# A change to a kernel

A Trainium2 kernel in Tile. Each change is traced through the code before it is run; then its result is given, and at the end why.

## The inputs

From the reference program:

~~~python
D_MODEL = 1024
BATCH = 1
SEQ = 1024
DEPTH = 2
HEAD_DIM = 64
N_A_LAYERS = DEPTH // 2
N_B_LAYERS = DEPTH - N_A_LAYERS
MEM_LEN = 256
MEM_HEADS = 4
MEM_W = MEM_HEADS * HEAD_DIM
CONV_W = D_MODEL - MEM_W
CONV_K = 31
NSA_HEADS = (D_MODEL - MEM_W) // HEAD_DIM
NSA_W = NSA_HEADS * HEAD_DIM
NSA_KV_GROUPS = 2
HEADS_PER_GROUP = NSA_HEADS // NSA_KV_GROUPS
CMP_L = 32
CMP_STRIDE = 16
CMP_HID = 256
SEL_L = 64
N_SEL = 16
WIN = 512
Q_BLOCK = 128
D_FF = 4 * D_MODEL
KV_W = 6 * NSA_KV_GROUPS * HEAD_DIM
A_IN_W = 2 * CONV_W + MEM_W
B_IN_W = NSA_W + MEM_W + 3 * NSA_HEADS
kernel_name = 'yoco_conformer_nsa_hybrid'
_drawn_inputs = setup_inputs
def setup_inputs(seed: int = 0) -> dict:
    key = jax.random.key(seed)
    ks = iter(jax.random.split(key, 32))
    def w(shape, fan_in):
        return jax.random.normal(next(ks), shape, jnp.float32) * fan_in ** -0.5
    def gain(shape):
        return 1.0 + 0.1 * jax.random.normal(next(ks), shape, jnp.float32)
    def bias(shape):
        return 0.01 * jax.random.normal(next(ks), shape, jnp.float32)
    return {
        'x': jax.random.normal(next(ks), (BATCH, SEQ, D_MODEL), jnp.float32),
        'mem': jax.random.normal(next(ks), (BATCH, MEM_LEN, D_MODEL), jnp.float32),
        'norm_mix_g': gain((DEPTH, D_MODEL)),
        'norm_mlp_g': gain((DEPTH, D_MODEL)),
        'mem_norm_g': gain((D_MODEL,)),
        'w_mem_kv': w((DEPTH, D_MODEL, 2 * MEM_W), D_MODEL),
        'mem_q_norm_g': gain((DEPTH, HEAD_DIM)),
        'mem_k_norm_g': gain((DEPTH, HEAD_DIM)),
        'w_out': w((DEPTH, D_MODEL, D_MODEL), D_MODEL),
        'w_mlp_in': w((DEPTH, D_MODEL, D_FF), D_MODEL),
        'w_mlp_out': w((DEPTH, D_FF, D_MODEL), D_FF),
        'a_w_in': w((N_A_LAYERS, D_MODEL, A_IN_W), D_MODEL),
        'a_b_glu': bias((N_A_LAYERS, 2 * CONV_W)),
        'a_dw': w((N_A_LAYERS, CONV_K, CONV_W), CONV_K),
        'a_dw_b': bias((N_A_LAYERS, CONV_W)),
        'a_ln_g': gain((N_A_LAYERS, CONV_W)),
        'a_ln_b': bias((N_A_LAYERS, CONV_W)),
        'b_w_in': w((N_B_LAYERS, D_MODEL, B_IN_W), D_MODEL),
        'b_gate_b': bias((N_B_LAYERS, 3 * NSA_HEADS)),
        'b_q_norm_g': gain((N_B_LAYERS, HEAD_DIM)),
        'kv_norm_g': gain((D_MODEL,)),
        'w_kv': w((D_MODEL, KV_W), D_MODEL),
        'k_norm_g': gain((3, HEAD_DIM)),
        'cmp_pe_k': 0.1 * jax.random.normal(next(ks), (CMP_L, HEAD_DIM), jnp.float32),
        'cmp_pe_v': 0.1 * jax.random.normal(next(ks), (CMP_L, HEAD_DIM), jnp.float32),
        'cmp_w1_k': w((CMP_L * HEAD_DIM, CMP_HID), CMP_L * HEAD_DIM),
        'cmp_w2_k': w((CMP_HID, HEAD_DIM), CMP_HID),
        'cmp_w1_v': w((CMP_L * HEAD_DIM, CMP_HID), CMP_L * HEAD_DIM),
        'cmp_w2_v': w((CMP_HID, HEAD_DIM), CMP_HID),
    }
def setup_inputs(seed=0):
    import zlib
    import numpy as np
    out = dict(_drawn_inputs(seed))
    spreads = {}
    factors = {'mem_norm_g': 6.467,
     'mem_q_norm_g': 8.0,
     'mem_k_norm_g': 8.0,
     'a_b_glu': 8.0,
     'a_dw_b': 5.399,
     'a_ln_b': 8.0,
     'b_gate_b': 28.633,
     'b_q_norm_g': 8.0,
     'kv_norm_g': 3.464,
     'k_norm_g': 8.0,
     'cmp_pe_k': 8.0,
     'cmp_pe_v': 3.608}
    for name, (base, spread) in spreads.items():
        noise = np.random.default_rng([zlib.crc32(name.encode()), seed]).standard_normal(out[name].shape)
        drawn = base * np.exp(spread * noise) if base else spread * noise
        out[name] = __import__('jax').numpy.asarray(drawn.astype(out[name].dtype))
    for name, factor in factors.items():
        out[name] = (out[name] * factor).astype(out[name].dtype)
    return out
~~~

## The kernel

This version passes the check below. Parts that the changes do not touch are left out, as marked.

~~~python
import heapq
from contextlib import ExitStack
import concourse.bass as bass
import concourse.tile as tile
from concourse import mybir
from concourse.masks import make_identity
F32 = mybir.dt.float32
F32R = mybir.dt.float32r
I32 = mybir.dt.int32
AF = mybir.ActivationFunctionType
ALU = mybir.AluOpType
AX = mybir.AxisListType
MIXORD1 = (0, 1, 2, 3, 6, 7, 4, 5)
NHID = 6
NRAW, NHL, NRAWA, NHLA, NPT = 3, 5, 3, 4, 3
NDVE, NDVEB, MAPOS = 22, 31, 1
NRM = 1
ZP, LOP = 0, (1, 3, 5)
WG = 2
MIXORD = (4, 5, 6, 7, 0, 1, 2, 3)
MIXORD0 = (0, 1, 2, 3, 4, 5, 6, 7)
# ... lines 22 to 28 stand in the diff
NEG = -1e30
C_MIX0, C_MIX1, C_MLP0, C_MLP1, C_KV, C_MEM = 0, 8, 16, 24, 32, 40
C_BGLU, C_LNG, C_LNB, C_PEK, C_PEV, C_DWB = 48, 60, 66, 72, 88, 104
NCOLS = 110
R_MK, R_KN, R_GB = 0, 128, 320
NROWS, NQ = 356, 192
class K:
    def __init__(self):
        self.now = 0.0
        self.queue = []
        self.seq = 0
        self.running = False
    def pe(self, ns):
        self.now += ns
        if not self.running:
            self.run(self.now)
    def run(self, until):
        self.running = True
        while self.queue and self.queue[0][0] <= until:
            t, _, gen = heapq.heappop(self.queue)
            self.now = max(self.now, t)
            wait = next(gen, None)
            if wait is not None:
# ... lines 52 to 56 left out
    def flush(self):
        self.run(float("inf"))
def mm3(k, ps, terms):
    nc = k.nc
    n = len(terms)
    for i, (lh, ll, rh, rl) in enumerate(terms):
        nc.tensor.matmul(ps, lhsT=lh, rhs=rh, start=(i == 0), stop=False)
        nc.tensor.matmul(ps, lhsT=lh, rhs=rl, start=False, stop=False)
        nc.tensor.matmul(ps, lhsT=ll, rhs=rh, start=False, stop=(i == n - 1))
    return 3 * n * ps.shape[-1] / 2.4
def split(nc, hi, lo, src, eng=None):
    return (nc.scalar.activation(hi, src, AF.Copy),
            (eng or nc.vector).tensor_tensor(lo, src, hi.bitcast(F32), op=ALU.subtract))
def rsqrt(nc, r, m, t):
    nc.vector.tensor_scalar(r.bitcast(I32), m.bitcast(I32), -0.5, 1597463007.0, op0=ALU.mult, op1=ALU.add)
    for _ in range(3):
# ... lines 73 to 75 left out
def weight(k, src, scales=None, pool=None, raw=None):
    nc = k.nc
    n = src.shape[-1]
    if raw is None:
        raw = k.wpool.tile([P, 512], F32, tag="raw", name="raw", bufs=k.nraw)
        nc.sync.dma_start(raw[:, :n], src)
    hl = (pool or k.wpool).tile([P, 2, 512], F32R, tag="hl", name="hl", bufs=4 if pool else k.nhl)
    if scales is None:
        nc.scalar.activation(hl[:, 0, :n], raw[:, :n], AF.Copy)
        k.last_lo = k.lo_eng.tensor_tensor(hl[:, 1, :n], raw[:, :n], hl[:, 0, :n].bitcast(F32), op=ALU.subtract)
    else:
        w = n // len(scales)
        for i, g in enumerate(scales):
            s = slice(i * w, (i + 1) * w)
            nc.scalar.activation(hl[:, 0, s], raw[:, s], AF.Copy, scale=g)
            nc.vector.scalar_tensor_tensor(hl[:, 1, s], raw[:, s], g, hl[:, 0, s].bitcast(F32),
                                           op0=ALU.mult, op1=ALU.subtract)
    return hl[:, :, :n]
def weights(k, src, n, pool=None):
    out = []
    for a in range(0, src.shape[-1], 512):
        hl = weight(k, src[:, a:a + 512], pool=pool)
        out += [hl[:, :, j:j + n] for j in range(0, hl.shape[-1], n)]
    return out
def sq_add(k, acc, xk, first, eng=None):
# ... lines 101 to 103 left out
    else:
        sq = k.tmp.tile([P, HF], F32, tag="sq", name="sq", bufs=2)
        nc.scalar.activation(sq, xk, AF.Square)
        (eng or nc.gpsimd).tensor_tensor(acc, acc, sq, op=ALU.add)
def col_stats(k, parts, n, eps, ps=None):
    nc = k.nc
    if ps is None:
        ps = k.psum.tile([P, HF], F32, tag=k.tag, name="ps_n", bufs=k.nps)
# ... lines 112 to 131 left out
    for kt in range(KT):
        h = k.tmp.tile([P, HF], F32, tag="sq", name="h", bufs=2)
# ... lines 134 to 142 left out
    sq = pool.tile([P, nh * 64], F32, tag="hsq", name="hsq", bufs=1)[:n]
# ... lines 144 to 161 left out
    ps = k.psum.tile([P, HF], F32, tag=k.tag, name="ps_dk", bufs=k.nps)[:, :nh * n].rearrange("p (h t) -> p h t", h=nh)
# ... lines 163 to 177 left out
def mem_kv(k, mp, zp, kv0, kv1, kvd, room):
# ... lines 179 to 181 left out
        raw = mp.tile([P, 1024], F32, tag="mraw", name="mraw", bufs=2)
        nc.sync.dma_start(raw, k.i["memT"][i])
        for j in range(2):
            t = k.hid.tile([P, 2, 2, 256], F32R, tag="hid", name="mh", bufs=4)
# ... lines 186 to 198 left out
    ms, rm, t2 = (zp.tile([P, 2], F32, name=n) for n in ("ms", "rm", "t2"))
    def product(l):
        pss = [k.psum.tile([P, HF], F32, tag="mm", name="ps_mkv", bufs=4) for _ in range(2)]
        for kt in range(KT):
            at = slice(kt % 2 * 512, kt % 2 * 512 + 512)
            hl = weight(k, k.i["w_mem_kv"][l, kt // 2][:, at], raw=raws[kt // 2][:, at] if l == 0 else None)
            for tt in range(2):
                ah = mh[kt][:, 0, tt * P:(tt + 1) * P]
                al = mh[kt][:, 1, tt * P:(tt + 1) * P]
                nc.tensor.matmul(pss[tt], lhsT=ah, rhs=hl[:, 0], start=(kt == 0), stop=False)
                nc.tensor.matmul(pss[tt], lhsT=ah, rhs=hl[:, 1], start=False, stop=False)
                nc.tensor.matmul(pss[tt], lhsT=al, rhs=hl[:, 0], start=False, stop=(kt == KT - 1))
        k.pe(10400)
        return pss
    def put(l, tt, ps, KS, V):
        kv = zp.tile([P, HF], F32, tag="kv", name="kv", bufs=2)
        nc.scalar.activation(kv, ps, AF.Copy, scale=rm[:, tt:tt + 1])
# ... lines 216 to 222 left out
        raw = mp.tile([P, 1024], F32, tag="mraw", name="mraw", bufs=2)
        nc.sync.dma_start(raw, k.i["mem"][i])
        nc.scalar.activation(raw, raw, AF.Square, accum_out=ms[:, i:i + 1])
# ... lines 226 to 232 left out
    KS, V = kv1()
# ... lines 234 to 241 left out
    pss = [k.psum.tile([P, HF], F32, tag="mm", name="ps_tok", bufs=4) for _ in range(2)]
    for c in range(4):
        cs = slice(c * P, c * P + P)
        ps = pss[c // 2][:, c % 2 * 256:c % 2 * 256 + 256]
# ... lines 246 to 248 left out
def mem_attention(k, mp, q, kv, bufs, dst, tag):
    nc = k.nc
    KS, V = kv
    b1, b2, b3, b4 = bufs
    def bank(name):
        return k.psum.tile([P, HF], F32, tag=tag, name=name, bufs=3 if tag == "s" else 4)
    def values(h, cp, pt):
        T = bank("ps_t").rearrange("p (k c t) -> p k c t", k=2, c=2)
        for kt in range(2):
            for c in range(2):
                nc.tensor.transpose(T[:, kt, c], pt[:, c, kt * P:(kt + 1) * P], k.ident)
        PT = []
        for kt in range(2):
            PT.append(mp.tile([P, 2, 256], F32R, tag="acc", name="PT", bufs=b3))
# ... lines 263 to 266 left out
        for kt in range(2):
            nc.tensor.matmul(O, lhsT=V[:, kt, h], rhs=PT[kt][:, 0], start=(kt == 0), stop=False)
            nc.tensor.matmul(O, lhsT=V[:, kt, h], rhs=PT[kt][:, 1], start=False, stop=(kt == 1))
        ev = mp.tile([64, 2, 256], F32, tag="sq", name="ev", bufs=2)
# ... lines 271 to 300 left out
    yield 6000
def load_mix(k, act, src, kts, pool=None, tag="raw", bufs=2):
    for kt in kts:
        if pool is None:
            raw = act[kt][:, 1].bitcast(F32)
        else:
            raw = pool.tile([P, HF], F32, tag=tag, name="mix", bufs=bufs)
        k.nc.sync.dma_start(raw, src[:, kt])
        split(k.nc, act[kt][:, 0], act[kt][:, 1], raw)
def w_out(k, l, mix, x, resid, order):
    nc = k.nc
    acc = k.tmp.tile([P, HF], F32, tag="acc", name="acc", bufs=2)
    for o in range(0, KT, WG):
        rs, ps = [], []
        for i in range(WG):
            rs.append(k.tmp.tile([P, HF], F32, tag="a", name="rs", bufs=2))
            nc.sync.dma_start(rs[i], resid[:, o + i])
            ps.append(k.psum.tile([P, HF], F32, tag=k.tag, name="ps_wo", bufs=k.nps))
        for g, kts in ((order[0] // 4, order[:4]), (order[4] // 4, order[4:])):
            w = [weights(k, k.i["w_out"][l, o + i][:, 512 * g:512 * g + 512], P) for i in range(WG)]
            for kt in kts:
                for i in range(WG):
                    wh, wl = (w[i][kt % 4][:, x] for x in range(2))
                    nc.tensor.matmul(ps[i], lhsT=wh, rhs=mix[kt][:, 0], start=kt == order[0], stop=False)
                    nc.tensor.matmul(ps[i], lhsT=wh, rhs=mix[kt][:, 1], start=False, stop=False)
                    nc.tensor.matmul(ps[i], lhsT=wl, rhs=mix[kt][:, 0], start=False, stop=kt == order[-1])
        for i in range(WG):
            nc.vector.tensor_add(x[o + i], ps[i], rs[i])
            sq_add(k, acc, x[o + i], o + i == 0, nc.vector if o + i > 5 else None)
        k.pe(24 * WG * HF / 2.4)
    for o in range(KT):
        a, g = mix[order[o]], k.cols[:, (C_MLP0, C_MLP1)[l] + o:][:, 0:1]
        nc.scalar.activation(a[:, 0], x[o], AF.Copy, scale=g)
        nc.vector.scalar_tensor_tensor(a[:, 1], x[o], g, a[:, 0].bitcast(F32), op0=ALU.mult, op1=ALU.subtract)
    return inv_rms(k, acc)
def inv_rms(k, acc):
    ps = k.psum.tile([P, HF], F32, tag=k.tag, name="ps_n", bufs=k.nps)
    d = col_stats(k, [acc], 1024, 1e-6, ps)
    yield None
# ... lines 340 to 391 stand in the diff
    for j in range(2):
        ps = k.psum.tile([P, HF], F32, tag=k.tag, name="ps_i", bufs=k.nps)
        for g in range(2):
            w = weights(k, k.i["w_mlp_in"][l, 2 * c + j][:, 512 * g:512 * g + 512], P)
            for kt in range(4 * g, 4 * g + 4):
                wh, wl = (w[kt % 4][:, x] for x in range(2))
# ... lines 398 to 534 stand in the diff
    acc = k.psum.tile([P, HF], F32, tag="ca", name="ca", bufs=1)
    for lag in range(31):
        src, w = v[:, 32 - lag:32 - lag + HF], taps[:, i, lag:lag + 1]
        if lag == 0:
            nc.vector.tensor_scalar(acc, src, w, k.cols[:, C_DWB + i:C_DWB + i + 1], op0=ALU.mult, op1=ALU.add)
        elif lag < nd:
            nc.vector.scalar_tensor_tensor(out if lag == 30 else acc, src, w, acc, op0=ALU.mult, op1=ALU.add)
        elif lag == nd:
            more = pool.tile([P, HF], F32, tag="cmore", name="cmore", bufs=1)
            nc.scalar.activation(more, src, AF.Copy, scale=w)
        else:
            pr = pool.tile([P, HF], F32, tag="cprod", name="cprod", bufs=2)
            nc.scalar.activation(pr, src, AF.Copy, scale=w)
            nc.gpsimd.tensor_tensor(more, more, pr, op=ALU.add)
    if more is not None:
        nc.vector.tensor_add(out, acc, more)
    if i == 0:
        nc.gpsimd.tensor_copy(csum, out)
    else:
        nc.gpsimd.tensor_tensor(csum, csum, out, op=ALU.add)
def layer0(k, act, later, finish, dst, kvd, m0d, room, act_b):
    nc, tc = k.nc, k.tc
    h = act
    with ExitStack() as left:
        lp = left.enter_context(tc.tile_pool(name="mkv0", bufs=1, side="left"))
        kv = (lp.tile([P, 4, 256], F32R, name="KS0"), lp.tile([P, 2, 4, P], F32R, name="V0"))
        ep = left.enter_context(tc.tile_pool(name="early", bufs=1, side="left"))
        zp = left.enter_context(tc.tile_pool(name="mkvz", bufs=1, side="left"))
        mqp = left.enter_context(tc.tile_pool(name="mq0", bufs=1, side="left"))
        def half(i, hf, w, v):
            a = ep.tile([P, HF], F32, tag="glu", name="glu", bufs=1)
            for part in range(2):
                ps = k.psum.tile([P, HF], F32, tag="s", name="ps_a", bufs=3)
                k.pe(mm3(k, ps, [(w[part][kt][:, 0], w[part][kt][:, 1], h[hf][kt][:, 0], h[hf][kt][:, 1]) for kt in range(KT)]))
                nc.scalar.activation((a, ps)[part], ps, (AF.Identity, AF.Tanh)[part],
                                     bias=k.bgh[:, 6 * part + i:6 * part + i + 1], scale=0.5)
            nc.vector.scalar_tensor_tensor(v, ps, 1.0, a, op0=ALU.add, op1=ALU.mult)
        def first(i, pr):
            ws[i] = [weights(k, k.i["a_w"][part * 6 + i], P, pr if part and i else None) for part in range(2)]
            vA = ep.tile([P, 32 + HF], F32, tag="vA", name="vA", bufs=3)
            nc.gpsimd.memset(vA[:, 0:32], 0.0)
            half(i, 0, ws[i], vA[:, 32:])
            return vA
        ws = {}
        with tc.tile_pool(name="xfront", bufs=1, side="right") as xp:
            def load(hf):
                x, acc = [], [xp.tile([P, HF], F32, tag="facc", name="facc", bufs=4) for _ in range(2)]
                for kt in range(KT):
                    x.append(xp.tile([P, HF], F32, tag="x", name="x", bufs=15))
# ... lines 584 to 587 left out
                    sq = xp.tile([P, HF], F32, tag="fsq", name="fsq", bufs=2)
# ... lines 589 to 610 left out
        vB, cvs, csum, taps = later()
        pr = left.enter_context(tc.tile_pool(name="pair", bufs=1, side="right"))
# ... lines 613 to 616 left out
        k.lo_eng = nc.gpsimd
# ... lines 618 to 654 left out
    ps = k.psum.tile([P, HF], F32, tag=k.tag, name="ps_mu", bufs=k.nps)
    nc.tensor.matmul(ps, lhsT=k.ones, rhs=csum, start=True, stop=True)
    acc = csum
# ... lines 658 to 663 left out
        t = csum if n == 0 else k.tmp.tile([P, HF], F32, tag="acc" if n == 3 else "a", name="csq", bufs=2)
        if n == 3:
            acc = t
        mark = nc.scalar.activation(t, c, AF.Square)
# ... lines 668 to 673 left out
    k.marks = [mark] if early else []
# ... lines 675 to 678 left out
        z = k.tmp.tile([P, HF], F32, tag="sq", name="z", bufs=2)
# ... lines 680 to 692 left out
    kt = 0
    for src in srcs:
        parts = src.shape[-1] // n
        hl = weight(k, src, [k.cols[:, scol + kt + j:scol + kt + j + 1] for j in range(parts)])
# ... lines 697 to 717 left out
    for cs, ps in pss:
# ... lines 719 to 734 left out
        kt = 2 * s
# ... lines 736 to 772 left out
    ps = k.psum.tile([P, HF], F32, tag="b", name="ps_c", bufs=2)[:, :256]
    for q in range(8):
        hl = weight(k, k.i["cmp_w1"][which, q])
# ... lines 776 to 789 left out
    nc.scalar.activation(u, u, AF.Copy, scale=0.5)
# ... lines 791 to 804 left out
    steps = compress(k, cp, pss[0], hf, 0, tail, B, scr)
# ... lines 806 to 812 left out
    ps = k.psum.tile([P, HF], F32, tag="b", name="ps_c2", bufs=2)[0:64, 0:64]
    for j in range(2):
        nc.tensor.matmul(ps, lhsT=hT[:, j], rhs=w2[:, 0, j], start=(j == 0), stop=(j == 1))
# ... lines 816 to 820 left out
    ps = k.psum.tile([P, HF], F32, tag="b", name="ps_dc", bufs=2)[:, 0:64]
# ... lines 822 to 831 left out
        hd = cp.tile([P, 2, 2, 64], F32, tag="kn", name="hd")
# ... lines 833 to 838 left out
        ps = k.psum.tile([P, HF], F32, tag="b", name="ps_c3", bufs=2)[:, 0:64]
# ... lines 840 to 868 left out
        ps = k.psum.tile([P, HF], F32, tag="a", name="ps_dk", bufs=4)
# ... lines 870 to 875 left out
def nsa_masks(k, edge, cm):
    nc = k.nc
    z = edge[:, P:2 * P]
    nc.gpsimd.memset(edge[:, P:4 * P], 0.0)
    nc.gpsimd.affine_select(edge[:, 0:P], z, [[1, P]], compare_op=ALU.is_ge, fill=NEG, base=-1, channel_multiplier=-1)
    nc.gpsimd.affine_select(edge[:, 4 * P:], z, [[-1, P]], compare_op=ALU.is_ge, fill=NEG, base=0, channel_multiplier=1)
    nc.gpsimd.memset(cm, NEG)
    for c in range(8):
        if c < 4:
            nc.gpsimd.affine_select(cm[:, c, 0:31], z[:, :31], [[-16, 31]], compare_op=ALU.is_ge, fill=NEG,
                                    base=128 * c - 31, channel_multiplier=1)
        else:
            nc.gpsimd.memset(cm[:, c, 0:31], 0.0)
            nc.gpsimd.affine_select(cm[:, c, 32:64], z[:, :32], [[-16, 32]], compare_op=ALU.is_ge, fill=NEG,
                                    base=128 * c - 527, channel_multiplier=1)
def nsa(k, pool, psum, hf, q, mq, gate, KcS, Vc, masks, Kd, Vd, kvd, pslot, mem_dst, out):
# ... lines 892 to 895 left out
    ring = [0]
# ... lines 897 to 900 left out
        return psum.tile([P, HF], F32, tag="c", name="ps_s", bufs=k.nc_)
# ... lines 902 to 931 left out
        last = KS[:, win0 + c * P:win0 + c * P + P + 64]
# ... lines 933 to 1009 left out
    def values(blocks, twice, dst):
        O = psum.tile([P, HF], F32, tag="o", name="ps_o", bufs=1)[:, :256]
        first = True
        for x in range(0, len(blocks), 2):
# ... lines 1014 to 1020 left out
            PT = pool.tile([P, 2, 512], F32R, tag="PT", name="PT", bufs=NPT)
# ... lines 1022 to 1040 left out
    def units():
        KS = pool.tile([P, 4, 256], F32R, tag="KS", name="KSm", bufs=1)
# ... lines 1043 to 1048 left out
        for g in range(2):
            KS = pool.tile([P, 2 * 1024 + 64], F32R, tag="KS", name="KS", bufs=1)
# ... lines 1051 to 1058 left out
    todo = units()
# ... lines 1060 to 1070 left out
def attention(k, hf, x, acc, act, slot, pslot, gate, KcS, Vc, hTA, tail, masks, mixd, kvd, Kd, Vd):
    nc, tc, ins = k.nc, k.tc, k.i
    h = act
    with tc.tile_pool(name=f"psa{hf}", bufs=1, space=bass.MemoryType.PSUM) as k.psum, \
            tc.tile_pool(name=f"lay2{hf}", bufs=1, side="right") as lay, \
            tc.tile_pool(name=f"wa{hf}", bufs=1, side="right") as k.wpool:
        lay.tile([P, 40], F32, name="lay2")
        with tc.tile_pool(name=f"na{hf}", bufs=1, side="right") as k.tmp:
            k.start(norm_steps(k, h, x, [acc], None))
            k.flush()
        with tc.tile_pool(name=f"pa{hf}", bufs=1, side="right") as cp:
# ... lines 1082 to 1101 left out
    with tc.tile_pool(name=f"lay4{hf}", bufs=1, side="right") as lay, \
            tc.tile_pool(name=f"nsa{hf}", bufs=1, side="right") as pool, \
# ... lines 1104 to 1106 left out
def build(tc, ins, out):
# ... lines 1108 to 1110 left out
    k.nraw, k.nhl, k.tag, k.lo_eng = NRAW, NHL, "mm", nc.vector
    def pool(es, name, side="left"):
        return es.enter_context(tc.tile_pool(name=name, bufs=1, side=side))
    def lay(es, size, name, side="left"):
        if size:
            pool(es, name, side).tile([P, size // 4], F32, name=name)
    def psum_pool(name):
        return tc.tile_pool(name=name, bufs=1, space=bass.MemoryType.PSUM)
    with ExitStack() as es:
        cp = pool(es, "const")
        dram = es.enter_context(tc.tile_pool(name="scr", bufs=1, space=bass.MemoryType.DRAM))
# ... lines 1122 to 1124 left out
        k.ident = cp.tile([P, P], F32, name="ident")
# ... lines 1126 to 1133 left out
        xs = dram.tile([2, P, KT, HF], F32, name="xs")
        mixd = dram.tile([2, P, KT, HF], F32, name="mixd")
# ... lines 1136 to 1138 left out
        k.wpool = pool(es, "w")
        k.hid = pool(es, "hid")
        k.tmp = pool(es, "tmp")
        k.rpool = k.tmp
        lay(es, 704, "lay0")
        ap = pool(es, "act")
        def act_tiles(hf):
            return [ap.tile([P, 2, HF], F32R, tag=f"act{hf}{kt}", name=f"act{hf}{kt}", bufs=1) for kt in range(KT)]
        def slots(p, name):
            return lambda j, shape, dtype, nm: p.tile(shape, dtype, tag=f"{name}{j}", name=nm, bufs=1)
        pslot = [slots(ap, f"act{hf}") for hf in range(2)]
        act = [act_tiles(0), []]
        rest, cv = ExitStack(), ExitStack()
# ... lines 1152 to 1154 left out
        def later():
            rp = pool(rest, "vB", "right")
            kept.append([rp.tile([P, 32 + HF], F32, name=f"vB{i}") for i in range(6)])
            kept.extend(conv_out(0))
            kept.append(rp.tile([P, 6, 31], F32, name="taps"))
            return kept
        kept = []
        k.nps = 4
        psA = ExitStack()
        k.psum = psA.enter_context(psum_pool("ps0"))
        kl = K()
        kl.__dict__.update({n: v for n, v in k.__dict__.items() if n not in ("now", "queue", "seq", "running")})
        kl.tag, kl.nps = "s", 3
        def finish_conv(hf, cvs, csum):
            steps = conv_norm(kl, act[hf], cvs, csum, hf == 0, [i for i in (MIXORD0, MIXORD)[hf] if i < 6])
            next(steps)
            yield
            if hf == 0:
                next(steps, None)
            load_mix(k, act[hf], mixd[hf], (6, 7), kl.tmp, "a", 2)
            next(steps, None)
            yield kl.marks
        m0d = dram.tile([P, 3072], F32, name="m0d")
        layer0(k, act, later, lambda *a: finish_conv(0, *a), mem_dst(mixd, 0), kvd, m0d,
               lambda i: pslot[1](4 + i, [P, 2 * HF], F32, "mkvw"), lambda: act_tiles(1))
        vB, cvs, csum, taps = kept
        late = pool(es, "late")
        gate = late.tile([P, 8, 36], F32, name="gate")
        KcS = [late.tile([P, 2, 64], F32R, name=f"KcS{v}") for v in range(2)]
        Vc = [late.tile([P, 2, P], F32R, name=f"Vc{v}") for v in range(2)]
        hTA = late.tile([P, 2, 64], F32, name="hTA")
        tail = late.tile([P, 4, 8], F32, name="tail")
        masks = (late.tile([P, 5 * P], F32, name="edge"), late.tile([P, 8, 64], F32, name="cm"))
        lay(es, 768, "lay1")
        xp = pool(es, "x")
        xslot = [slots(xp, f"x{hf}") for hf in range(2)]
        def x_tiles(hf):
            ts = [xslot[hf](j, [P, 2, HF], F32, f"x{hf}{j}") for j in range(4)]
            return [ts[kt // 2][:, kt % 2] for kt in range(KT)]
        x = [x_tiles(0)]
        def acc_tile(kk):
            return kk.tmp.tile([P, HF], F32, tag="acc", name="acc", bufs=2)
        k.lo_eng = nc.gpsimd
        def out0(hf):
            return w_out(k, 0, act[hf], x[hf], ins["x"][hf], (MIXORD0, MIXORD)[hf])
        def after0(hf, acc):
            def after(o):
                if o == 0:
                    acc.append(acc_tile(k))
                nc.sync.dma_start(xs[hf, :, o], x[hf][o])
                sq_add(k, acc[0], x[hf][o], o == 0)
            return after
        ka = K()
        ka.nc, ka.tc, ka.i = nc, tc, ins
        ka.cols, ka.rows, ka.ident, ka.ones = k.cols, k.rows, k.ident, k.ones
        ka.mqg, ka.kng = k.mqg, k.kng
# ... lines 1211 to 1217 stand in the diff
        nc.sync.dma_start(mq, m0d[:, 0:1024].rearrange("p (a h f) -> p a h f", a=2, h=4))
# ... lines 1219 to 1266 stand in the diff
    c = np.ascontiguousarray
    def kin(w):
        n = w.shape[1] // 128
        return c(w.reshape(8, 128, n, 128).transpose(2, 1, 0, 3).reshape(n, 128, 1024))
    def ktok(w, per):
        n = w.shape[1]
        return c(w.reshape(-1, per, 128, n).transpose(0, 2, 1, 3).reshape(-1, 128, per * n))
    def col(v):
        return v.reshape(-1, 128).T
    L = 2
    a_w = g["a_w_in"][0]
    b_w = g["b_w_in"][0]
    w_kv = g["w_kv"]
# ... lines 1280 to 1288 left out
    return {
        "cols": c(cols), "rows": c(rows),
        "x": c(x.reshape(2, 512, 8, 128).transpose(0, 3, 2, 1)),
        "taps": c(g["a_dw"][0][::-1].reshape(31, 6, 128).transpose(2, 1, 0).reshape(128, 186)),
        "memT": ktok(c(mem.T), 4), "mem": c(mem.reshape(2, 128, 1024)),
        "w_mem_kv": np.stack([ktok(g["w_mem_kv"][l], 2) for l in range(L)]),
        "w_out": np.stack([kin(g["w_out"][l]) for l in range(L)]),
        "w_mlp_in": np.stack([kin(g["w_mlp_in"][l]) for l in range(L)]),
        "w_mlp_out": c(g["w_mlp_out"].reshape(L, 32, 128, 1024)),
# ... lines 1298 to 1304 left out
def kernel(**inputs):
# ... lines 1306 to 1309 left out
    arrays, ins = {}, {}
    for name, a in pack(inputs).items():
        arrays[f"in_{name}_dram"] = a
        ins[name] = nc.dram_tensor(f"in_{name}_dram", a.shape, mybir.dt.from_np(a.dtype), kind="ExternalInput").ap()
# ... lines 1314 to 1319 left out
~~~

## The check

Each version is built for the chip and then run in the instruction-level simulator with its race detector on. The run must end, and the outputs must be finite and agree with the reference within bounds. A version can fail by a data race, a semaphore race, a deadlock, NaN or inf, wrong values, a read of memory that it has not written, or a refusal by the build. The simulator fills memory that was never written with NaN and refuses most reads of bytes that still belong to an earlier tile. Tile gives a tile its slot at its first write; tiles of one tag take their slots in the order in which the code first writes them, while other ready work may be reordered; a deadlock over slots is found when the kernel is built.

## Change 1, to the kernel above

~~~diff
--- before.py
+++ after.py
@@ -22,7 +22,8 @@
 SUBP = (0, 2)
 ORDER = "B0A1M0X0B1A2A3B2A4B3A5B4B5F0M1Z0G0N1"
 MQB = 2
-MB = (1, 2)
+MB = (2, 4)
+PLAIN = 4
 P = 128
 KT = 8
 HF = 512
@@ -340,52 +341,6 @@
     r = k.rpool.tile([P, HF], F32, tag="diag", name="r", bufs=1)
     k.nc.scalar.activation(r, col_bcast(k, d, ps), AF.Copy)
     yield r
-def mlp(k, l, x, act, rms, after, order):
-    nc = k.nc
-    h = [act[kt] for kt in order]
-    NC = 16
-    marks, r = [], []
-    def proj_in(c):
-        hs = []
-        both = c == 0 and k.nps == 4
-        for js in ((0, 1),) if both else ((0,), (1,)):
-            ps = [k.psum.tile([P, HF], F32, tag=k.tag, name="ps_i", bufs=k.nps) for _ in js]
-            for g in range(2):
-                w = [weights(k, k.i["w_mlp_in"][l, 2 * c + j][:, 512 * g:512 * g + 512], P) for j in js]
-                for kt in range(4 * g, 4 * g + 4):
-                    for p_, w_ in zip(ps, w):
-                        wh, wl = (w_[kt % 4][:, x] for x in range(2))
-                        nc.tensor.matmul(p_, lhsT=wh, rhs=h[kt][:, 0], start=kt == 0, stop=False)
-                        nc.tensor.matmul(p_, lhsT=wh, rhs=h[kt][:, 1], start=False, stop=False)
-                        nc.tensor.matmul(p_, lhsT=wl, rhs=h[kt][:, 0], start=False, stop=kt == KT - 1)
-                if c == 0 and (both or js[0] == 0 and g):
-                    r.extend([next(rms)] if both else rms)
-            for p_ in ps:
-                hs.append(k.hid.tile([P, 2, HF], F32R, tag="hid", name="hid", bufs=4))
-                a = k.tmp.tile([P, HF], F32, tag="a", name="a", bufs=2)
-                nc.vector.scalar_tensor_tensor(a, p_, 0.0, r[1], op0=ALU.max, op1=ALU.mult)
-                nc.scalar.activation(a, a, AF.Square)
-                _, m = split(nc, hs[-1][:, 0], hs[-1][:, 1], a)
-            k.pe(24 * len(js) * HF / 2.4)
-        marks.append((m, k.last_lo))
-        return hs
-    def proj_out(c, hs, last):
-        for oh in range(2):
-            ws = [weights(k, k.i["w_mlp_out"][l, 2 * c + j][:, oh * 512:oh * 512 + 512], P) for j in range(2)]
-            for i in range(4):
-                o = 4 * oh + i
-                ps = k.psum.tile([P, HF], F32, tag=k.tag, name="ps_mo", bufs=k.nps)
-                t = mm3(k, ps, [(ws[j][i][:, 0], ws[j][i][:, 1], hs[j][:, 0], hs[j][:, 1]) for j in range(2)])
-                nc.vector.tensor_add(x[o], x[o], ps)
-                if last:
-                    after(o)
-                k.pe(t)
-    cur = proj_in(0)
-    for c in range(NC):
-        nxt = proj_in(c + 1) if c + 1 < NC else None
-        proj_out(c, cur, c == NC - 1)
-        cur = nxt
-    return marks
 def hidden(k, l, c, act, order, r, rms, dst):
     nc = k.nc
     h = [act[kt] for kt in order]
@@ -398,137 +353,183 @@
                 nc.tensor.matmul(ps, lhsT=wh, rhs=h[kt][:, 0], start=kt == 0, stop=False)
                 nc.tensor.matmul(ps, lhsT=wh, rhs=h[kt][:, 1], start=False, stop=False)
                 nc.tensor.matmul(ps, lhsT=wl, rhs=h[kt][:, 0], start=False, stop=kt == KT - 1)
-            if c == j == 0 and g:
+            if g and not r:
                 r.extend(rms)
         a = dst(j)
         nc.vector.scalar_tensor_tensor(a, ps, 0.0, r[1], op0=ALU.max, op1=ALU.mult)
         nc.scalar.activation(a, a, AF.Square)
         k.pe(24 * HF / 2.4)
         yield j, a
-def mlp_seven(k, l, x, act, rms0, second, hd, slot, psum, orders, after, more):
-    nc, G = k.nc, 2
-    n16 = 16 // G
-    add, sub = ALU.add, ALU.subtract
-    def wout(c, j, oh):
-        return k.i["w_mlp_out"][l, 2 * c + j][:, oh * 512:oh * 512 + 512]
-    count = [0]
-    def leaf():
-        count[0] += 1
-        n = count[0] % NHID
-        p, b = (k.hid, 4) if n < 4 else (more, NHID - 4)
+class Seven:
+    G = 2
+    def __init__(self, k, l, x, act, orders, p1, more, slot, hd, cut):
+        self.k, self.l, self.x, self.act, self.orders = k, l, x, act, orders
+        self.p1, self.more, self.slot, self.hd, self.cut = p1, more, slot, hd, cut
+        self.count, self.r, self.marks, self.ring, self.first = 0, ([], []), [], {"b": 0, "w": 0}, True
+    def wout(self, c, j, oh):
+        return self.k.i["w_mlp_out"][self.l, 2 * c + j][:, oh * 512:oh * 512 + 512]
+    def leaf(self):
+        self.count += 1
+        n = self.count % NHID
+        p, b = (self.k.hid, 4) if n < 4 else (self.more, NHID - 4)
         return p.tile([P, 2, HF], F32R, tag="hid", name="leaf", bufs=b)
-    r = []
-    p1 = [k.tmp.tile([P, HF], F32, tag="acc" if i < 2 else "sq", name="p1", bufs=2) for i in range(4)]
-    def first(g):
+    def hiddens(self, cs, hf, rms):
+        k, nc = self.k, self.k.nc
         hs = []
-        for c in range(G * g, G * g + G):
-            for j, a in hidden(k, l, c, act[0], orders[0], r, rms0,
+        for c in cs:
+            for j, a in hidden(k, self.l, c, self.act[hf], self.orders[hf], self.r[hf], rms,
                                lambda j: k.tmp.tile([P, HF], F32, tag="a", name="a", bufs=2)):
-                nc.sync.dma_start(hd[c, j], a)
-                hs.append(leaf())
-                split(nc, hs[-1][:, 0], hs[-1][:, 1], a)
+                if c in self.cut:
+                    nc.sync.dma_start(self.hd[c, j], a)
+                hs.append(self.leaf())
+                _, m = split(nc, hs[-1][:, 0], hs[-1][:, 1], a)
+                self.marks.append((m, k.last_lo))
                 yield hs
-    def early(g, hs):
-        for j in range(2):
-            ws = [weights(k, wout(G * g + y, j, 0), P) for y in range(G)]
-            for i in range(4):
-                ps = k.psum.tile([P, HF], F32, tag=k.tag, name="ps_mo", bufs=k.nps)
-                t = mm3(k, ps, [(ws[y][i][:, 0], ws[y][i][:, 1], hs[2 * y + j][:, 0], hs[2 * y + j][:, 1]) for y in range(G)])
-                if j:
-                    nc.vector.tensor_add(x[0][i], x[0][i], ps)
-                elif g == 0:
-                    nc.scalar.activation(p1[i], ps, AF.Copy)
-                else:
-                    nc.vector.tensor_add(p1[i], p1[i], ps)
-                k.pe(t)
-            yield None
-    def steps():
-        todo = [first(g) for g in range(n16)]
+    def product(self, cs, hs, oh, js, into):
+        k, nc = self.k, self.k.nc
+        ws = [(weights(k, self.wout(c, j, oh), P), hs[2 * y + j]) for y, c in enumerate(cs) for j in js]
+        for i in range(4):
+            ps = k.psum.tile([P, HF], F32, tag=k.tag, name="ps_mo", bufs=k.nps)
+            t = mm3(k, ps, [(w[i][:, 0], w[i][:, 1], h[:, 0], h[:, 1]) for w, h in ws])
+            into(i, ps)
+            k.pe(t)
+    def outs(self, cs, hf, hs, after=None):
+        nc, x = self.k.nc, self.x
+        def add(oh):
+            def into(i, ps):
+                o = 4 * oh + i
+                nc.vector.tensor_add(x[hf][o], x[hf][o], ps)
+                if after:
+                    after(o)
+            return into
+        def sum1(i, ps):
+            if self.first:
+                nc.scalar.activation(self.p1[i], ps, AF.Copy)
+            else:
+                nc.vector.tensor_add(self.p1[i], self.p1[i], ps)
+        if cs[0] in self.cut:
+            self.product(cs, hs, 0, (0,), sum1)
+            self.first = False
+            yield
+            self.product(cs, hs, 0, (1,), add(0))
+        else:
+            self.product(cs, hs, 0, (0, 1), add(0))
+            yield
+            self.product(cs, hs, 1, (0, 1), add(1))
+        yield
+    def plain(self, groups, hf, rms, after=None):
+        ahead = NHID - 2 * self.G
+        todo = [self.hiddens(cs, hf, rms) for cs in groups]
         for hs in todo[0]:
             yield
-        for g in range(n16):
-            if g + 1 < n16:
-                for _ in range(NHID - 2 * G):
-                    nxt = next(todo[g + 1])
+        for n, cs in enumerate(groups):
+            last = n + 1 == len(groups)
+            if not last:
+                for _ in range(ahead):
+                    nxt = next(todo[n + 1])
                     yield
-            yield from early(g, hs)
-            if g + 1 < n16:
-                for nxt in todo[g + 1]:
+            yield from self.outs(cs, hf, hs, after if last else None)
+            if not last:
+                for nxt in todo[n + 1]:
                     yield
                 hs = nxt
-    todo = steps()
-    for _ in range(3 * G * n16 - 2):
-        next(todo)
-    rms1 = second()
-    list(todo)
-    with k.tc.tile_pool(name="st", bufs=1, side="right") as pool:
-        ring = {"b": 0, "w": 0}
-        def tile(tag, bufs):
-            return pool.tile([P, HF], F32, tag=tag, name=tag, bufs=bufs)
-        r = []
-        def pairs(g):
-            out = []
-            for c in range(G * g, G * g + G):
-                t = slot(4 + ring["b"] % 4, [P, 2, HF], F32, "b2")
-                ring["b"] += 1
-                for _ in hidden(k, l, c, act[1], orders[1], r, rms1, lambda j: t[:, j]):
-                    pass
-                out.append(t)
-            return out
-        def late(g, b2):
-            cs = range(G * g, G * g + G)
-            ops = []
-            for c, t in zip(cs, b2):
-                b11, b21 = (tile("b1", 6) for _ in range(2))
-                for j, b in enumerate((b11, b21)):
-                    nc.sync.dma_start(b, hd[c, j])
-                a11, a12, a21, a22 = (tile("wr", 11) for _ in range(4))
-                for a, (j, oh) in ((a21, (0, 1)), (a22, (1, 1)), (a11, (0, 0)), (a12, (1, 0))):
-                    nc.sync.dma_start(a, wout(c, j, oh))
-                b12, b22 = t[:, 0], t[:, 1]
-                s1, t2 = tile("ws", 3), tile("bt", 3)
-                sv, te = nc.gpsimd.tensor_tensor, nc.vector.tensor_tensor
-                te(b11, b12, b11, op=sub)
-                te(t2, b22, b11, op=sub)
-                sv(s1, a21, a22, op=add)
-                sv(a21, a11, a21, op=sub)
-                sv(a11, s1, a11, op=sub)
-                te(b12, b22, b12, op=sub)
-                te(b21, b21, t2, op=sub)
-                sv(a12, a12, a11, op=sub)
-                ops.append({6: (a11, t2), 7: (a21, b12), 4: (a22, b21), 5: (s1, b11), 3: (a12, b22)})
-            last = g == n16 - 1
-            for chain in (((6, 1, 0), (7, 1, 4), (4, 0, 4)), ((5, 1, 4), (3, 1, 0))):
-                ps = [psum.tile([P, HF], F32, tag="mm", name="ps_mo", bufs=6) for _ in range(4)]
-                for z, (p, hf, o) in enumerate(chain):
-                    ws, bs = [], []
-                    for op in ops:
-                        ws.append(slot(ring["w"] % 4, [P, 2, HF], F32R, "wl"))
-                        ring["w"] += 1
-                        split(nc, ws[-1][:, 0], ws[-1][:, 1], op[p][0], nc.gpsimd)
-                        bs.append(leaf())
-                        split(nc, bs[-1][:, 0], bs[-1][:, 1], op[p][1])
-                    for i in range(4):
-                        m = slice(i * P, i * P + P)
-                        for y in range(G):
-                            for q, (u, v) in enumerate(((0, 0), (0, 1), (1, 0))):
-                                nc.tensor.matmul(ps[i], lhsT=ws[y][:, u, m], rhs=bs[y][:, v], start=z + y + q == 0,
-                                                 stop=y == G - 1 and q == 2, skip_group_check=z > 0)
-                        nc.vector.tensor_add(x[hf][o + i], x[hf][o + i], ps[i])
-                        if last and (p, hf, o) in ((4, 0, 4), (5, 1, 4), (3, 1, 0)):
-                            after(hf, o + i)
-                        if last and p == 6:
-                            after(0, i)
-                    k.pe(12 * G * HF / 2.4)
-        cur = pairs(0)
-        for g in range(n16):
-            nxt = pairs(g + 1) if g + 1 < n16 else None
-            late(g, cur)
+    def pairs(self, cs, rms):
+        k = self.k
+        out = []
+        for c in cs:
+            t = self.slot(4 + self.ring["b"] % 4, [P, 2, HF], F32, "b2")
+            self.ring["b"] += 1
+            for _ in hidden(k, self.l, c, self.act[1], self.orders[1], self.r[1], rms, lambda j: t[:, j]):
+                pass
+            out.append(t)
+        return out
+    def late(self, pool, psum, cs, b2, chains, after, sizes, kept=None):
+        k, nc, x, slot = self.k, self.k.nc, self.x, self.slot
+        add, sub = ALU.add, ALU.subtract
+        def tile(tag):
+            return pool.tile([P, HF], F32, tag=tag, name=tag, bufs=sizes[tag])
+        ops = []
+        for c, t in zip(cs, b2):
+            b11, b21 = (tile("b1") for _ in range(2))
+            for j, b in enumerate((b11, b21)):
+                nc.sync.dma_start(b, self.hd[c, j])
+            a11, a12, a21, a22 = (tile("wr") for _ in range(4))
+            for a, (j, oh) in ((a21, (0, 1)), (a22, (1, 1)), (a11, (0, 0)), (a12, (1, 0))):
+                nc.sync.dma_start(a, self.wout(c, j, oh))
+            b12, b22 = t[:, 0], t[:, 1]
+            s1, t2 = tile("ws"), tile("bt")
+            sv, te = nc.gpsimd.tensor_tensor, nc.vector.tensor_tensor
+            te(b11, b12, b11, op=sub)
+            te(t2, b22, b11, op=sub)
+            sv(s1, a21, a22, op=add)
+            sv(a21, a11, a21, op=sub)
+            sv(a11, s1, a11, op=sub)
+            te(b12, b22, b12, op=sub)
+            te(b21, b21, t2, op=sub)
+            sv(a12, a12, a11, op=sub)
+            if kept is not None:
+                for d, o in zip(kept(c), (s1, a12, b11, b22)):
+                    nc.sync.dma_start(d, o)
+            ops.append({6: (a11, t2), 7: (a21, b12), 4: (a22, b21), 5: (s1, b11), 3: (a12, b22)})
+        for chain in chains:
+            ps = [psum.tile([P, HF], F32, tag="mm", name="ps_mo", bufs=6) for _ in range(4)]
+            for z, (p, hf, o) in enumerate(chain):
+                ws, bs = [], []
+                for op in ops:
+                    ws.append(slot(self.ring["w"] % 4, [P, 2, HF], F32R, "wl"))
+                    self.ring["w"] += 1
+                    split(nc, ws[-1][:, 0], ws[-1][:, 1], op[p][0], nc.gpsimd)
+                    bs.append(self.leaf())
+                    split(nc, bs[-1][:, 0], bs[-1][:, 1], op[p][1])
+                for i in range(4):
+                    m = slice(i * P, i * P + P)
+                    for y in range(self.G):
+                        for q, (u, v) in enumerate(((0, 0), (0, 1), (1, 0))):
+                            nc.tensor.matmul(ps[i], lhsT=ws[y][:, u, m], rhs=bs[y][:, v], start=z + y + q == 0,
+                                             stop=y == self.G - 1 and q == 2, skip_group_check=z > 0)
+                    nc.vector.tensor_add(x[hf][o + i], x[hf][o + i], ps[i])
+                    if after:
+                        after(p, i)
+                k.pe(12 * self.G * HF / 2.4)
+    def add_p1(self, i):
+        for hf, o in ((0, i), (0, i + 4), (1, i), (1, i + 4)):
+            self.k.nc.gpsimd.tensor_tensor(self.x[hf][o], self.x[hf][o], self.p1[i], op=ALU.add)
+    def lates(self, pool, psum, groups, rms, chains, after, sizes, kept=None):
+        cur = self.pairs(groups[0], rms)
+        for g, cs in enumerate(groups):
+            last = g + 1 == len(groups)
+            nxt = None if last else self.pairs(groups[g + 1], rms)
+            self.late(pool, psum, cs, cur, chains, after if last else None, sizes, kept)
             if 0 < g < 5:
-                for hf, o in ((0, 0), (0, 4), (1, 0), (1, 4)):
-                    nc.gpsimd.tensor_tensor(x[hf][o + g - 1], x[hf][o + g - 1], p1[g - 1], op=add)
+                self.add_p1(g - 1)
             cur = nxt
-        k.flush()
+    def fifth(self, cs, kept, after=None):
+        k, nc, x = self.k, self.k.nc, self.x
+        ws, hs = ([], []), ([], [])
+        for z in range(2):
+            for c in cs:
+                ws[z].append(weight(k, kept(c)[z]))
+                raw = k.wpool.tile([P, 512], F32, tag="raw", name="raw", bufs=k.nraw)
+                nc.sync.dma_start(raw, kept(c)[2 + z])
+                hs[z].append(self.leaf())
+                split(nc, hs[z][-1][:, 0], hs[z][-1][:, 1], raw)
+        for two in ((0, 1), (2, 3)):
+            ps = [k.psum.tile([P, HF], F32, tag=k.tag, name="ps_mo", bufs=k.nps) for _ in two]
+            for z in range(2):
+                for i, p_ in zip(two, ps):
+                    m = slice(i * P, i * P + P)
+                    for y in range(self.G):
+                        w, h = ws[z][y], hs[z][y]
+                        for q, (u, v) in enumerate(((0, 0), (0, 1), (1, 0))):
+                            nc.tensor.matmul(p_, lhsT=w[:, u, m], rhs=h[:, v], start=z + y + q == 0,
+                                             stop=y == self.G - 1 and q == 2, skip_group_check=z > 0)
+                    o = (4, 0)[z] + i
+                    nc.vector.tensor_add(x[1][o], x[1][o], p_)
+                    if after:
+                        after(o)
+            k.pe(24 * self.G * HF / 2.4)
+            yield
+CHAINS = (((6, 1, 0), (7, 1, 4), (4, 0, 4)), ((5, 1, 4), (3, 1, 0)))
 def conv(k, i, v, taps, out, csum, pool, nd):
     nc = k.nc
     more = None
@@ -1211,7 +1212,7 @@
         ka.lo_eng = nc.vector
         ka.nraw, ka.nhl, ka.tag, ka.nps, ka.nc_, ka.nt_ = NRAWA, NHLA, "a", 4, 3, 2
         cv.close()
-        r = out0(0)
+        r0 = out0(0)
         cvs, csum = conv_out(1)
         mq = xslot[1](0, [P, 2, 4, P], F32, "mqB")
         kv = (xslot[1](1, [P, 4, 256], F32R, "KS0B"), xslot[1](2, [P, 2, 4, P], F32R, "V0B"))
@@ -1219,48 +1220,85 @@
         nc.sync.dma_start(kv[0].bitcast(F32), m0d[:, 1024:2048].rearrange("p (h t) -> p h t", h=4))
         nc.sync.dma_start(kv[1].bitcast(F32), m0d[:, 2048:3072].rearrange("p (t h d) -> p t h d", t=2, h=4))
         k.start(mem_attention(k, k.tmp, mq, kv, (2, 2, 2, 1), mem_dst(mixd, 1), "s"), 20000)
-        acc = []
-        marks = mlp(k, 0, x[0], act[0], r, after0(0, acc), MIXORD0)
-        k.flush()
-        acc = acc[0]
-        x.append(x_tiles(1))
-        nsa_masks(k, *masks)
-        nc.gpsimd.tensor_scalar(KcS[0][:, :, 32:64], k.ident[:, 0:64].rearrange("p (a b) -> p a b", a=2), 0.0, None,
-                                op0=ALU.mult)
-        for i in range(6):
-            with tc.issue_after(marks[MB[0] + MB[1] * i][0].ins), tc.issue_after(marks[MB[0] + MB[1] * i][1].ins):
-                conv(k, i, vB[i], taps, cvs[i], csum, None, NDVEB)
-        with tc.tile_pool(name="ln1", bufs=1, side="right") as kl.tmp:
-            list(finish_conv(1, cvs, csum))
-        cv.close()
-        rest.close()
-        psA.close()
-        k.psum = es.enter_context(psum_pool("ps2"))
-        k.nps = 2
+        more = pool(es, "hid2")
+        acc, acc1 = [], []
+        hd = dram.tile([16, 2, P, HF], F32, name="hd0")
+        sd = dram.tile([16, 4, P, HF], F32, name="sd")
+        whole = [(c, c + 1) for c in range(0, PLAIN, 2)]
+        cut = [(c, c + 1) for c in range(PLAIN, 16, 2)]
+        def kept(c):
+            return [sd[c, j] for j in range(4)]
+        with tc.tile_pool(name="p1", bufs=1, side="left") as p1p:
+            p1 = [p1p.tile([P, HF], F32, name=f"p1{i}") for i in range(4)]
+            m0 = Seven(k, 0, x, act, (MIXORD0, MIXORD), p1, more, pslot[0], hd, range(PLAIN, 16))
+            todo = m0.plain(whole + cut, 0, r0)
+            for _ in range(48 - 2):
+                next(todo)
+            k.flush()
+            nsa_masks(k, *masks)
+            nc.gpsimd.tensor_scalar(KcS[0][:, :, 32:64], k.ident[:, 0:64].rearrange("p (a b) -> p a b", a=2), 0.0, None,
+                                    op0=ALU.mult)
+            for i in range(6):
+                mark = m0.marks[MB[0] + MB[1] * i]
+                with tc.issue_after(mark[0].ins), tc.issue_after(mark[1].ins):
+                    conv(k, i, vB[i], taps, cvs[i], csum, None, NDVEB)
+            with tc.tile_pool(name="ln1", bufs=1, side="right") as kl.tmp:
+                list(finish_conv(1, cvs, csum))
+            cv.close()
+            rest.close()
+            psA.close()
+            k.psum = es.enter_context(psum_pool("ps2"))
+            k.nps = 2
+            x.append(x_tiles(1))
+            with psum_pool("ps20") as ps3:
+                with tc.tile_pool(name="wb0", bufs=1, side="right") as wb:
+                    ka.psum, ka.wpool, ka.tmp, ka.rpool, ka.tag, ka.nps = ps3, k.wpool, wb, k.tmp, "mm", 6
+                    ka.nraw, ka.nhl, ka.lo_eng = NRAW, NHL, k.lo_eng
+                    r1 = iter(list(w_out(ka, 0, act[1], x[1], ins["x"][1], MIXORD)))
+                list(todo)
+                def after(p, i):
+                    if p == 6:
+                        after0(0, acc)(i)
+                    if p == 4:
+                        after0(0, acc)(4 + i)
+                with tc.tile_pool(name="st0", bufs=1, side="right") as st:
+                    m0.lates(st, ps3, cut, r1, CHAINS[:1], after, {"b1": 6, "wr": 8, "ws": 3, "bt": 3}, kept)
+                    k.flush()
+        ka.tag, ka.nps, ka.nraw, ka.nhl, ka.lo_eng = "a", 4, NRAWA, NHLA, nc.vector
         def attend(hf, acc):
             attention(ka, hf, x[hf], acc, act[hf], xslot[hf], pslot[hf], gate, KcS, Vc, hTA, tail, masks, mixd, kvd, Kd,
                       Vd)
-        attend(0, acc)
-        r = out0(1)
-        acc = []
-        mlp(k, 0, x[1], act[1], r, after0(1, acc), MIXORD)
+        attend(0, acc[0])
+        for cs in cut:
+            list(m0.fifth(cs, kept))
+        list(m0.plain(whole, 1, None, after0(1, acc1)))
         k.flush()
-        attend(1, acc[0])
+        attend(1, acc1[0])
         act = [act_tiles(hf) for hf in range(2)]
         x = [x_tiles(hf) for hf in range(2)]
         load_mix(k, act[0], mixd[0], MIXORD, k.wpool, "raw", k.nraw)
         rms0 = w_out(k, 1, act[0], x[0], xs[0], MIXORD)
         ka.rpool = pool(es, "rb", "right")
         hd = dram.tile([16, 2, P, HF], F32, name="hd")
+        p1 = [k.tmp.tile([P, HF], F32, tag="acc" if i < 2 else "sq", name="p1", bufs=2) for i in range(4)]
+        m1 = Seven(k, 1, x, act, (MIXORD, MIXORD1), p1, more, pslot[0], hd, range(16))
+        groups = [(c, c + 1) for c in range(0, 16, 2)]
+        todo = m1.plain(groups, 0, rms0)
+        for _ in range(48 - 2):
+            next(todo)
         ps3 = es.enter_context(psum_pool("ps3"))
-        def second():
-            with tc.tile_pool(name="wb", bufs=1, side="right") as wb:
-                ka.psum, ka.wpool, ka.tmp, ka.tag, ka.nps = ps3, k.wpool, wb, "mm", 6
-                ka.nraw, ka.nhl = NRAW, NHL
-                load_mix(ka, act[1], mixd[1], MIXORD1)
-                return iter(list(w_out(ka, 1, act[1], x[1], xs[1], MIXORD1)))
-        mlp_seven(k, 1, x, act, rms0, second, hd, pslot[0], ps3, (MIXORD, MIXORD1),
-                  lambda hf, o: nc.sync.dma_start(out[hf, :, o], x[hf][o]), pool(es, "hid2"))
+        with tc.tile_pool(name="wb", bufs=1, side="right") as wb:
+            ka.psum, ka.wpool, ka.tmp, ka.tag, ka.nps = ps3, k.wpool, wb, "mm", 6
+            ka.nraw, ka.nhl = NRAW, NHL
+            load_mix(ka, act[1], mixd[1], MIXORD1)
+            rms1 = iter(list(w_out(ka, 1, act[1], x[1], xs[1], MIXORD1)))
+        list(todo)
+        def after1(p, i):
+            for hf, o in {6: ((0, i),), 4: ((0, 4 + i),), 5: ((1, 4 + i),), 3: ((1, i),)}.get(p, ()):
+                nc.sync.dma_start(out[hf, :, o], x[hf][o])
+        st = pool(es, "st", "right")
+        m1.lates(st, ps3, groups, rms1, CHAINS, after1, {"b1": 6, "wr": 11, "ws": 3, "bt": 3})
+        k.flush()
 def pack(inputs):
     import numpy as np
     g = {n: np.asarray(a) for n, a in inputs.items()}
~~~

### Trace

1. The hunks, in order.
- Constants: `MB = (2, 4)` and new `PLAIN = 4`.
- `mlp` goes. `hidden` now fills `r` on `if g and not r`.
- `mlp_seven` becomes class `Seven`: `hiddens`, `product`, `outs`, `plain`, `pairs`, `late`, `lates`, `fifth`. It touches `hid`/`leaf` tiles, `p1`, ring slots through `slot` (tags of the `act` pool), DRAM `hd` and the new `sd`, and PSUM tags "mm" of 4, 2 and 6 banks.
- `r` becomes `r0`.
- Layer 0: `more` is opened early; new pools "p1", "ps20", "wb0" and "st0"; `m0 = Seven(..., pslot[0], hd, range(PLAIN, 16))`. Half 1's `w_out` and first chain run before `attend(0)`; `fifth` and the plain groups of half 1 run after it.
- Layer 1: the same class, with `groups` of eight and both chains.

2. Marks. `marks[MB[0] + MB[1] * i]` for i = 0..5 gives 2, 6, ..., 22. `hiddens` appends one mark per leaf, so chunks 0..15 with two j each give 32. Are they all there when `conv` is traced? `plain` over 8 groups yields 4 for the first group, then 2 + 2 + 2 for each of seven groups, then 2: 48 in all. After `range(48 - 2)` only the last group's two outs steps remain, so all 32 marks exist. Each pair holds a vector instruction and `k.last_lo`.

3. `r` and its tile. In half 0, c = 0, j = 0, g = 1, `r.extend(rms)` consumes `r0` and gives `[None, r]`. Half 1 takes `r1 = iter(list(...))` through `pairs`. The later `m0.plain(whole, 1, None, ...)` finds `self.r[1]` filled, so `None` is never iterated. Both r tiles use tag "diag", bufs=1, in `k.tmp`. The second is written after every half-0 hidden is traced, so its write has no later reader of the first to wait for. `ka` had no `rpool` before this change until layer 1, so the attention code cannot allocate from it. This closes.

4. PSUM. ps0 held tags "mm" 4, "s" 3 and "ca" 1. After `psA.close()`, ps2 with `k.nps = 2` and ps20 with 6 make 8 banks. ps20 closes before `attention` opens its own pool. The last two outs steps run in ps2, two banks at a time, each evacuated by the add or copy that follows. In `late`, four "mm" tiles of six are held per chain; one chain ends before the next group needs more than two further ones. In `fifth`, two banks are taken per pair of i and drained after z = 1. Is the add between z = 0 and z = 1 legal? The Trainium skill's PSUM page says that the hardware allows a synchronised read of a partial sum mid-group; here the last z = 0 matmul of each i has `stop`, the z = 1 matmuls carry `skip_group_check`, and only the first matmul has `start`.

5. Arithmetic. `CHAINS[:1]` has products 6, 7 and 4, added to x[1][0..3], x[1][4..7] and x[0][4..7]. `fifth` reads `kept(c)` = s1, a12, b11, b22, stored after `te(b11, b12, b11)` and `sv(a12, a12, a11)`, so they equal `ops` entries 5 and 3. Its destinations `(4, 0)[z] + i` match chain 2. Product 1 goes to `p1` by `sum1`, a copy on the first cut group (4, 5) and adds afterwards; product 2 goes to x[0][0..3]. Six groups give g = 0..5, and `if 0 < g < 5` adds `p1` 0..3, all before the last group's `late` at g = 5 has finished? At g = 4 `add_p1(3)` follows `late`; at g = 5 `after` fires, so every sum is in. `after0` at i = 0 appends the accumulator first. Half 1's whole chunks get their outs after `fifth`, and `after0(1, acc1)` fires on the final group (2, 3). The sums agree.

6. Space. `st0` has 6 + 8 + 3 + 3 = 20 tiles of 2 KiB, 40 KiB, beside "hid2" 8 and "p1" 8: 56 KiB. Layer 1 holds `st` 46, "hid2" 8 and "rb" 2: also 56. The attention and ln1 phases gain 8 and 16 KiB, but their totals rest on left-out lines and cannot be formed.

7. Ring slots. `m0` gets `pslot[0]`, which is `slots(ap, "act0")`: `p.tile(shape, dtype, tag=f"{name}{j}", ..., bufs=1)`. `pairs` calls `self.slot(4 + self.ring["b"] % 4, ...)`: for c = 4, 5 tags act04 and act05, for 6, 7 act06 and act07, then act04 again. `late` uses j = 0..3 for "wl". `act_tiles(0)` gave the tiles of act[0] exactly the tags act00..act07, also bufs=1. So each first ring tile must take its slot from an act[0] tile. When is that tile released? The release depends on all of its accessors. The half-0 `hiddens` read `self.act[0]`, and all those reads are traced by step 46, so up to here the order is sound.

8. Does anything access the old act[0] tiles after the ring? After the `st0` block comes `attend(0, acc[0])`, which passes `act[hf]` with hf = 0. `act` is still the list from `act = [act_tiles(0), []]`; the only renewal, `act = [act_tiles(hf) for hf in range(2)]`, stands after `attend(1, acc1[0])`. Inside `attention`, `h = act`, then `k.start(norm_steps(k, h, x, [acc], None))`. The body of `norm_steps` is partly left out, but `h` is the argument that holds the normalised activations, so it accesses these tiles. In the removed code the layer-0 MLP used no `pslot[0]`, so act[0] was still the live tile at `attend(0)`.

9. The wait that results, by hand for act04. The first "b2" tile is first written in `hidden` for c = 4 by `nc.vector.scalar_tensor_tensor(a, ps, 0.0, r[1], ...)`. It needs the one act04 slot, so it waits for the release of act[0][4]. That release waits for the access in `norm_steps`. The norm takes `x[0]` and `acc[0]`; `acc[0]` is made by `after0(0, acc)`, which runs after the last `late`, and x[0][4..7] gets product 4 from there. Product 4 uses ops built on "b2" tiles. The ring tile waits for the norm and the norm waits for the ring tile. The "wl" tiles on act00..act03 close the same cycle. No reordering breaks it, since bufs=1 and both directions are data or slot waits.

10. Remaining places. Half 1's act[1] is kept for `plain(whole, 1)`; `attend(0)` gets only `pslot[0]` and `xslot[0]`, so x[1] and act[1] survive. Layer 1 is safe from the same fault, since act[0] is not used after its ring there and act was renewed before. `sd` and `hd0` are DRAM tiles written before they are read.

11. Weighing. The cycle over the act0 slots holds on every schedule and would be found when the kernel is built, before any value is computed. The one unformed risk ahead of it is space in the attention or ln1 phase, which is only possible. The forecast is a slot deadlock between the ring tiles of `m0.late` and the stale act[0] used by `attend(0)`.

Verdict before the run: it deadlocks (chance of passing: 7 in 100).

### Result

The version deadlocked.

~~~text
DeadlockException: Deadlock detected!
Tile gelu_8332 (needed by I-8333, InstDMACopy from kernel.py::805) is waiting for a slot of tag 'x02' of pool 'x' (bufs=1); all of that tag's slots are held by x02_2559.
Tile gelu_13382 (needed by I-13383, InstDMACopy from kernel.py::805) is waiting for a slot of tag 'x12' of pool 'x' (bufs=1); all of that tag's slots are held by x12_5711.
Tile b1_6826 (needed by I-6828, InstDMACopy from kernel.py::455) is waiting for a slot of tag 'b1' (without tag= or offset=, a tile's tag is its name) of pool 'st0' (bufs=6); all of that tag's slots are held by b1_6474, b1_6475, b1_6500, b1_6501, b1_6800, b1_6801.
Tile b2_6174 (needed by I-6210, InstTensorScalarPtr from kernel.py::359) is waiting for a slot of tag 'act04' of pool 'act' (bufs=1); all of that tag's slots are held by act04_98.
Tile wl_6570 (needed by I-6571, InstActivation from kernel.py::69) is waiting for a slot of tag 'act02' of pool 'act' (bufs=1); all of that tag's slots are held by act02_96.
Tile ps_i_6250 (needed by I-6256, InstMatmult from kernel.py::353) is waiting for a slot of tag 'mm' of pool 'ps2' (bufs=2); all of that tag's slots are held by ps_i_6175, ps_i_6212.
Tile wl_6530 (needed by I-6531, InstActivation from kernel.py::69) is waiting for a slot of tag 'act00' of pool 'act' (bufs=1); all of that tag's slots are held by act00_94.
Tile wl_6576 (needed by I-6577, InstActivation from kernel.py::69) is waiting for a slot of tag 'act03' of pool 'act' (bufs=1); all of that tag's slots are held by act03_97.
Tile hl_6345 (needed by I-6346, InstActivation from kernel.py::85) is waiting for a slot of tag 'hl' (without tag= or offset=, a tile's tag is its name) of pool 'w' (bufs=5); all of that tag's slots are held by hl_6253, hl_6270, hl_6290, hl_6307, hl_6328.
[cut]
~~~

## Trying a fix

Steps 7 to 9 found it: b2_6174 wants act04, held by act04_98, and wl_6530, wl_6570 and wl_6576 want act00, act02 and act03, held by act00_94, act02_96 and act03_97. attend(0, acc[0]) still names those holders. The message is cut. Fresh handles there free them.

~~~diff
--- before.py
+++ after.py
@@ -1269,4 +1269,5 @@
             attention(ka, hf, x[hf], acc, act[hf], xslot[hf], pslot[hf], gate, KcS, Vc, hTA, tail, masks, mixd, kvd, Kd,
                       Vd)
+        act[0] = act_tiles(0)
         attend(0, acc[0])
         for cs in cut:
~~~

The old act[0] tiles now end with half 0's hidden products, so the ring can take their slots, and the fresh tiles follow the last ring use. m0 shares the list but later reads only act[1]. The norm likely writes every fresh tile before a read, although its body is left out. The same tags add no space. A hidden fault in attention or in the order of the shared slots remains possible, but the printed counts close. Chance of passing: 82 in 100.

The patched version passed the check.

The pass confirms that fresh act[0] tiles before `attend(0, acc[0])` end the slot cycle, and that the forecast's worry about a hidden fault did not come true; the patched version was not run on a chip. The patch cures the fault and gives up no part of the change. That the norm writes each fresh tile before a read was a guess at left-out lines, marked likely; the run, in a simulator that refuses most reads of bytes that still belong to an earlier tile, agrees with it.

## Why change 1 failed

A tile keeps the slot of its `bufs=1` tag until its last traced access, so a scratch tile of that tag cannot get the slot while the earlier tile still has an access ahead that depends on the scratch work. The rule applies here because `slots(ap, "act0")` and `act_tiles` name the same tags of one pool. Before the change, the removed `mlp` used no `pslot[0]`, so act[0] could stay in use up to `attend(0)`.

On a chip. The build stops while the instructions are being ordered, so no program exists and nothing reaches a chip.

The trace in hindsight. The forecast was right, by the right cause; steps 7 to 9 decided it. Recounted: 48 steps, 32 marks, the highest mark used 22, six cut groups, 40 KiB for `st0` and 56 KiB with "hid2" and "p1" agree with the code.

One detail in step 9 is false: `acc[0]` is made by `after0(0, acc)`, "which runs after the last `late`". `after` is passed into the last `late` and fires inside it, in the product loop; the cycle is unchanged.

Step 8 rested on the left-out body of `norm_steps`; the pass with fresh tiles supports its reading. The patched version also settles the doubt of step 6 about space in the attention and ln1 phases, and bears out the PSUM and arithmetic checks of steps 4 and 5.

To carry over. When a change borrows the slots of a `bufs=1` tag as scratch, look for every later use of the Python handle that named the earlier tile. If that use depends on the scratch work, neither side can start. Renewing the handle after the borrowing ends the cycle, provided that the later use writes the tile before it reads it; if it needs the old contents, the scratch must use other slots or the contents must be saved first.
